# A change to a kernel

A Trainium2 kernel in raw Bass. Each change is traced through the code before it is run; then its result is given, and at the end why.

## The inputs

From the reference program:

~~~python
D_MODEL = 2048
BATCH = 1
SEQ = 256
DEPTH = 1
CHUNK = 64
PLE_DIM = 256
EPS = 1e-6
ATT_HEAD_DIM = 64
ATT_WIDTH = D_MODEL // 2
ATT_HEADS = ATT_WIDTH // ATT_HEAD_DIM
BAND_CHUNKS = 9
MAX_REL_DIST = 256
GLA_HEADS = 4
GLA_WIDTH = D_MODEL // 2
GLA_DV = GLA_WIDTH // GLA_HEADS
GLA_KEY_WIDTH = GLA_WIDTH // 2
GLA_DK = GLA_KEY_WIDTH // GLA_HEADS
GLA_GATE_RANK = 16
GLA_GATE_TAU = 16.0
MIX_WIDTH = ATT_WIDTH + GLA_WIDTH
IN_SPLITS = (ATT_WIDTH, ATT_WIDTH, ATT_WIDTH,
             GLA_KEY_WIDTH, GLA_KEY_WIDTH,
             GLA_WIDTH, GLA_WIDTH,
             GLA_GATE_RANK)
IN_PROJ_WIDTH = sum(IN_SPLITS)
D_FF = 5632
CONV_WIDTH = 3
HEAD_DIM = 64
A_Q_HEADS = 16
A_KV_HEADS = 4
A_GROUP = A_Q_HEADS // A_KV_HEADS
WINDOW = 128
B_HEADS = 16
BLOCK = 128
D_FF_2 = ((8 * D_MODEL // 3 + 255) // 256) * 256
A_Q_W = A_Q_HEADS * HEAD_DIM
A_KV_W = A_KV_HEADS * HEAD_DIM
B_W = B_HEADS * HEAD_DIM
IN_WIDTH = sum(IN_SPLITS_2)
_drawn_inputs = setup_inputs
def setup_inputs(seed=0):
    out = dict(first_inputs(seed))
    for name, value in second_inputs(seed + 1).items():
        if name != "x":
            out[name + "_2"] = value
    return out
def setup_inputs(seed=0):
    import zlib
    import numpy as np
    out = dict(_drawn_inputs(seed))
    spreads = {}
    factors = {'b_ffn_conv': 3.537,
     'norm_ple_w': 6.219,
     'norm_mix_g_2': 5.25,
     'sink_logits_2': 34.841,
     'norm_ffn_g_2': 4.071,
     'norm_final_g_2': 7.633}
    for name, (base, spread) in spreads.items():
        noise = np.random.default_rng([zlib.crc32(name.encode()), seed]).standard_normal(out[name].shape)
        drawn = base * np.exp(spread * noise) if base else spread * noise
        out[name] = __import__('jax').numpy.asarray(drawn.astype(out[name].dtype))
    for name, factor in factors.items():
        out[name] = (out[name] * factor).astype(out[name].dtype)
    return out
~~~

## The kernel

This version passes the check below. Parts that the changes do not touch are left out, as marked.

~~~python
from collections import namedtuple
from contextlib import ExitStack
import concourse.bass as bass
from concourse import mybir
F32 = mybir.dt.float32
F32R = mybir.dt.float32r
ACT = mybir.ActivationFunctionType
ALU = mybir.AluOpType
AXX = mybir.AxisListType.X
P = 128
T = 256
TB = T // P
# ... lines 13 to 16 left out
RING = 4
# ... lines 18 to 54 left out
C_UP2 = C_OUT2 + D // NT * 8
C_DOWN2 = C_UP2 + 2 * FF // NT * 8
A_IN1 = 1
A_OUT1 = A_IN1 + 6
A_UP1 = A_OUT1 + 2
A_DOWN1 = A_UP1 + 22
A_PROJ = A_DOWN1
A_PLE = A_PROJ + 2
A_IN2 = A_PLE + 2
A_BR = (A_IN2 + 9, A_IN2 + 8)
A_OUT2 = (A_BR[0] + 4, A_BR[1] + 4)
A_UP2 = (A_OUT2[0] + 2, A_OUT2[1] + 2)
A_DOWN2 = (A_UP2[0] + 11, A_UP2[1] + 11)
G_X1 = 0
G_Y1 = G_X1 + 8
G_F1 = G_Y1 + 4
G_P = G_F1 + 8
G_PLE = G_P + 1
G_X2 = G_PLE + 8
G_M2 = G_X2 + 8
G_F2 = G_M2 + 8
X_PLE, X_NORM = 0, 4
N_IN1, N_F1, N_PLE, N_END1, N_IN2, N_F2, N_END2 = range(7)
QG_COL, KG_COL, VG_COL = 0, GLA_KW, 2 * GLA_KW
QK_TILES = (4, 6, 7, 9)
V_TILES = (5, 8)
R_TILES = (10, 11)
GATE_SLOT, UP_SLOT, LOG_SLOT, DECAY_SLOT, GTURN_SLOT = 12, 15, 18, 24, 28
STATE_SLOT, ATTN_SLOT, OUT_SLOT, ROOT_SLOT = 33, 37, 41, 45
BAND_SLOTS = (51, 55, 59, 63, 70, 74, 83, 87)
SILU_SLOT = 91
W_TILE, S_TILE, IN2_TILES = 3, 9, 17
WINDOW_SLOTS = tuple(range(6, 38, 4))
STICK_TURN = 40
STICK_SLOTS = tuple(range(2, 34, 4))
TURN_IN, WEIGHTS, WEIGH = -2, 3, 4
TRIANGLE, STICK_WEIGH = 3, 4
def pair_at(starts, s):
    return starts.index(s) if s in starts else None
def banks(p):
    return 2 * (p % 2), 2 * (p % 2) + 1
def landed(n):
    return sum(2 if m < C_OUT1 and (m - C_IN1) // 8 in QK_TILES else 1 for m in range(n % RING, n + 1, RING))
def q_col(h):
    return QK_TILES[h // 4] * NT + h % 4 * HD
def k_col(h):
    return q_col(h) + NT // 2
def v_col(h):
    return V_TILES[h // 8] * NT + h % 8 * HD
Quad = namedtuple("Quad", "n half step j seven entry loads reused slots emptied rounded summed split opens ends")
def quads(stages, slots, between):
    made, loads, multiplied, rounded, summed, split = [], [0] * ENTRIES, 0, 0, 0, 0
    for first_half, orders, entry_of, at_end in stages:
        if made:
            multiplied, rounded, summed, split = [n + more for n, more in zip((multiplied, rounded, summed, split), between)]
        filled, at, behind = [0] * slots, 0, [0] * ENTRIES
        for half, order in enumerate(orders):
            sevens = [i for i, (_, seven) in enumerate(order) if seven]
            for i, (j, seven) in enumerate(order):
                places, emptied, e = [], [], entry_of(half * len(order) + i)
                if at_end and half == len(orders) - 1 and i == len(order) - 1:
                    at = slots - 4
                for size in ((3, 4) if seven else (4,)):
                    at = 0 if at + size > slots else at
                    places.append(at)
                    emptied.append(max(filled[at:at + size]))
                    for k in range(size):
                        filled[at + k] = multiplied + (k + 1 if seven else 2 * (k // 2 + 1))
                    multiplied += size
                    at += size
                loads[e] += 1
                group = sevens if seven else (0, len(order) - 1)
                made.append(Quad(len(made), first_half + half, i, j, seven, e, loads[e], behind[e], places, emptied,
                                 rounded, summed, split, i == group[0], i == group[-1]))
                behind[e] = split + 1
                rounded, split = rounded + (3 if seven else 1), split + (3 if seven else 1)
                summed += 3 if seven else 0
    return made
def multiplied_by(n):
    return sum(7 if q.seven else 4 for q in QUADS[:n + 1]) + (UP_BETWEEN[0] if n >= 2 * PER_HALF else 0)
# ... lines 135 to 141 stand in the diff
    if UP_SEVENS[it] == 1:
        return [(0, j) for j in (1, 2, 3, 4)] + [(0, 0), (1, 0)] + [(0, j) for j in (5, 6, 7)] + [(1, j) for j in range(1, 8)]
    return ([(0, j) for j in (2, 3, 4, 5)] + [(0, 0), (1, 0), (0, 6), (1, 2), (0, 1), (1, 1), (0, 7)]
            + [(1, j) for j in range(3, 8)])
def sevens_of(it):
    return [i for i in (4, 8) if i // 4 <= UP_SEVENS[it]]
def gate_whole(it):
    return (8, 9, 11)[UP_SEVENS[it]]
def sevens_ahead(it):
    return sum(UP_SEVENS[:it])
def merges_ahead(it):
    return 8 * len([n for n in UP_SEVENS[:it] if n])
def turned_bank(it):
    return 2 if any(UP_SEVENS[it + 1:it + 2]) else 0
ACT_STEPS = 5
SLOTS, ENTRIES = 11, 3
SUM_J = 9
PER_HALF = FKT // 2
EARLY, LATE = "8878787878787878787888", "8887878787878787878788"
ORDERS = [order_of(pattern, range(SUM_J), range(SUM_J, PER_HALF)) for pattern in (EARLY, LATE)]
UP_BETWEEN = (sum(UP_SEVENS), 1 + 2 * sum(UP_SEVENS), ACT_STEPS + 3 * sum(UP_SEVENS), 1 + 2 * sum(UP_SEVENS))
QUADS = quads(((0, (ORDERS[1], ORDERS[0]), lambda n: (0, 0, 1)[n] if n < 3 else (0, 2, 1)[n % 3], True),
               (2, (ORDERS[0], ORDERS[0]), lambda n: n if n < 2 else (2, 1, 0)[n % 3], False)), SLOTS, UP_BETWEEN)
QUADS1, QUADS2 = QUADS[:2 * PER_HALF], QUADS[2 * PER_HALF:]
LAST = QUADS1[-1]
UP_USED, UP_ROUNDED, UP_SUMMED, UP_SPLIT = multiplied_by(LAST.n), LAST.rounded + 1, LAST.summed, LAST.split + 1
UP_COPIED, UP_MERGED = 2, 16
SUM_ITS1, SUM_ITS2 = 5, 5
PIN_J = 13
SUM_GROUPS = (range(0, 1), range(1, 2), range(2, 5), range(5, SUM_J))
SCORES_FREE = 3 * P
SINK_FREE = SCORES_FREE + 4
NEG = -1e30
MASKED = -3e38
def pair(v, p):
    return v[p] if isinstance(v, tuple) else v
def two_blocks_kernel(nc, x, p, norm_mix_w, w_in, rel_bias, w_gate_up, b_gate, gla_norm_w, w_out, norm_ffn_w,
                      w_up, w_conv, b_conv, w_down, norm_ple_w, w_ple_gate, w_ple_proj, final_w,
                      norm_mix_g2, w_in2, sinks, w_bra, w_brb, w_out2, norm_ffn_g2, w_up2, w_down2, final_g2, out):
    ctx = ExitStack()
    with ctx:
        def sem(name):
            return ctx.enter_context(nc.semaphore(name))
        place = [nc.sbuf_base + (-nc.sbuf_base) % 64]
        def sb(name, shape, dt=F32, at=None):
            size = 4
            for n in shape[1:]:
                size *= n
            size += -size % 64
            if at is None:
                at = place[0]
                place[0] += size
            else:
                ends.append(at + size)
            return nc.alloc_sbuf_tensor_at(name, shape, dt, offset=at)
        ends = []
        vec = sb("vec", [P, 6 * KT + 4 * 2 * FKT])
        ss = sb("ss", [P, TB, 5])
        ssum = sb("ssum", [P, TB])
        nw = vec[:, 0:6 * KT].rearrange("p (n k) -> p n k", k=KT)
        cw = vec[:, 6 * KT:].rearrange("p (n k) -> p n k", k=2 * FKT)
        place[0] += -place[0] % 2048
        X = sb("X", [P, TB, D])
        stationary = place[0]
        A = sb("A", [P, KT, 2, T], F32R)
        AH, AL = A[:, :, 0, :], A[:, :, 1, :]
        WR = sb("WR", [P, RING, CHUNK_KT, NT])
        WH = sb("WH", [P, RING, CHUNK_KT, NT], F32R)
        WL = sb("WL", [P, RING, CHUNK_KT, NT], F32R)
        junk = sb("junk", [P, NT])
        ident = sb("ident", [P, P])
        neg_tri = sb("neg_tri", [P, P])
        neg_ones = sb("neg_ones", [P, P])
        neg_mask = sb("neg_mask", [P, P])
        smean = sb("smean", [P, TB])
        sroot = sb("sroot", [P, TB])
        inv = sb("inv", [P, 7, TB])
        base = place[0] + (-place[0]) % 512
        assert stationary % 2048 == 0 and base % 512 == 0
        P1 = sb("P1", [P, TB, R_TILES[0] * NT], at=base)
# ... lines 222 to 347 left out
        w_loaded = [sem(f"w_loaded{s}") for s in range(RING)]
        hi_done, lo_done, chunk_used = sem("hi_done"), sem("lo_done"), sem("chunk_used")
# ... lines 350 to 402 left out
        q_hi, q_sum, q_lo, q_used = sem("q_hi"), sem("q_sum"), sem("q_lo"), sem("q_used")
# ... lines 404 to 426 left out
        def sums_landed(q):
            n = [q.j in group for group in SUM_GROUPS].index(True)
# ... lines 429 to 443 left out
        def four(t, n):
            return t[:, n % RING:n % RING + 2].rearrange("p s k n -> p (s k) n")
# ... lines 446 to 453 left out
        def _(sp):
            def load(w, kt, cols, base, j, it=None, per=0):
                n = base + j
                first = it is None and n < RING
                at = n if it is None else n + per * it
                if not first:
                    sp.wait_ge(hi_done, at - RING + 1)
                    sp.wait_ge(lo_done, at - RING + 1)
                sp.dma_start(WR[:, n % RING], rows(w, kt, cols)).then_inc(w_loaded[n % RING], 16)
            def load_narrow(w, kt, cols, base, j, it, per):
                n = base + j
                sp.wait_ge(hi_done, n + per * it - RING + 1)
                sp.wait_ge(lo_done, n + per * it - RING + 1)
                sp.dma_start(WR[:, n % RING].rearrange("p a (b n) -> p (a b) n", n=T),
                             w[kt * P:(kt + 4) * P, cols].rearrange("(a p) n -> p a n", p=P)
                             ).then_inc(w_loaded[n % RING], 16)
            def tile(w, col, nk, base, j0, it=None, per=0, kt0=0):
                for q in range(nk // CHUNK_KT):
                    load(w, kt0 + CHUNK_KT * q, bass.ds(col, NT), base, j0 + q, it, per)
            def plain(w, base, n0, n1):
                with sp.Fori(n0, n1) as n:
                    tile(w, n * NT, KT, base, 0, n, 8)
            def load_x(n):
                cols = slice(n * T, (n + 1) * T)
                sp.dma_start(X[:, :, cols], x[:, cols].rearrange("(a p) n -> p a n", p=P)).then_inc(x_in[n], 16)
            load_x(0)
            sp.dma_start(WR[:, 0, 1], w_in[P:2 * P, QG1:QG1 + NT]).then_inc(w_loaded[0], 16)
            for n in range(1, KT // CHUNK_KT):
                load_x(n)
                load(w_in, CHUNK_KT * n, slice(QG1, QG1 + NT), C_IN1, n)
            def queries_and_keys(n, i):
                for q in range(KT // CHUNK_KT):
                    j = C_IN1 + 8 * n + q
                    sp.wait_ge(hi_done, j - RING + 1)
                    sp.wait_ge(lo_done, j - RING + 1)
                    for t, col in enumerate((QA1, KA1)):
                        cols = slice(col + i * (NT // 2), col + (i + 1) * (NT // 2))
                        sp.dma_start(WR[:, j % RING, :, t * (NT // 2):(t + 1) * (NT // 2)],
                                     rows(w_in, CHUNK_KT * q, cols)).then_inc(w_loaded[j % RING], 16)
            for n in range(1, GATE1 // NT):
                if n in QK_TILES:
                    queries_and_keys(n, QK_TILES.index(n))
                else:
                    col = (VA1 + V_TILES.index(n) * NT if n in V_TILES else
                           RG1 + R_TILES.index(n) * NT if n in R_TILES else QG1 + n * NT)
                    tile(w_in, col, KT, C_IN1 + 8 * n, 0)
            plain(w_out, C_OUT1, 0, D // NT)
            with sp.Fori(0, FF // NT) as n:
                for half in range(2):
                    for part in range(2):
                        for q in range(4):
                            load_narrow(w_up, 4 * q, bass.ds(n * NT + (part * FF + half * T), T), C_UP1,
                                        8 * half + 4 * part + q, n, 16)
            def load_sums(q):
                sp.dma_start(STA[:, q.j].rearrange("p h n -> p (h n)").bitcast(F32), sums_out[q.half // 2][q.j]
                             ).then_inc(sums_landed(q)[0], 16)
            def load_raw(w, q):
                if q.reused:
                    sp.wait_ge(q_lo, q.reused)
                sp.dma_start(raw_of(q)[:], rows(w, 2 * q.j, summed_columns(q.half, 0, 2))).then_inc(raw_in[q.entry], 16)
            sp.wait_ge(sums_stored, 16 * SUM_J)
            for q in QUADS1:
                if q.n == 2:
                    sp.wait_ge(chunk_used, C_DOWN1)
                if q.n == 4:
                    sp.wait_ge(h_lo, 1 + 2 * (FF // NT))
                load_raw(w_down, q)
                if 2 <= q.n < SUM_J + 2:
                    load_sums([s for s in QUADS1 if s.seven][q.n - 2])
                if q.half == 1 and q.step == 12:
                    sp.wait_ge(q_used, multiplied_by(PER_HALF + 8))
                    for n in range(2):
                        sp.wait_ge(hi_done, C_PROJ + n - RING + 1)
                        sp.wait_ge(lo_done, C_PROJ + n - RING + 1)
                        sp.dma_start(PWR[:, n], rows(w_ple_proj, 0, slice(n * NT, (n + 1) * NT))
                                     ).then_inc(w_loaded[n], 16)
            sp.wait_ge(q_used, multiplied_by(QUADS1[-2].n))
            for n in range(2, D // NT):
                load(w_ple_proj, 0, bass.ds(n * NT, NT), C_PROJ, n)
            plain(w_ple_gate, C_PLE, 0, D // NT)
            plain(w_in2, C_IN2, 0, 8704 // NT)
            with sp.Fori(0, D // NT) as n:
                tile(w_bra, n * NT, KT // 2, C_BR, 0, n, 8)
                tile(w_brb, n * NT, KT // 2, C_BR, 4, n, 8)
            plain(w_out2, C_OUT2, 0, D // NT)
            for it in range(FF // NT):
                for i, (a, j) in enumerate(up_order(it)):
                    load(w_up2, 2 * j, slice(a * FF + it * NT, a * FF + (it + 1) * NT), C_UP2 + 16 * it, i)
            sp.wait_ge(sums_stored, 16 * (SUM_J + SUM_ITS2))
            for q in QUADS2:
                n = q.n - QUADS2[0].n
                if n == 0:
                    sp.wait_ge(hi_done, C_DOWN2 - RING + 1)
                elif n == 1:
                    sp.wait_ge(hi_done, C_DOWN2 - 2)
                    sp.wait_ge(lo_done, C_DOWN2 - 2)
                if n == 3:
                    sp.wait_ge(hb_turned, 2 * (FF // NT))
                load_raw(w_down2, q)
                if n == 2:
                    sp.wait_ge(chunk_used, C_DOWN2)
                if 2 <= n < SUM_J + 2:
                    load_sums([s for s in QUADS2 if s.seven][n - 2])
            for ready, cols in ((scaled_act, slice(0, 2 * NT)), (scaled_dve, slice(2 * NT, D))):
                sp.wait_ge(ready, 2)
                sp.dma_start(out[0:P, cols], X[:, 0, cols]).then_inc(out_done, 16)
            for n, ready, count in ((0, scaled_act, 3), (3, scaled_dve, 3), (1, scaled_act, 4), (2, scaled_dve, 4)):
                sp.wait_ge(ready, count)
                sp.dma_start(out[P:T, n * NT:(n + 1) * NT], X[:, 1, n * NT:(n + 1) * NT]).then_inc(out_done, 16)
            sp.wait_ge(out_done, 16 * 6)
        @block.gpsimd
        def _(pool):
            pool.memset(ident[:], 0.0).then_inc(mask_step, 1)
            pool.wait_ge(mask_step, 1)
            pool.affine_select(out=ident[:], in_=ident[:], compare_op=ALU.not_equal, fill=1.0, base=0,
                               pattern=[[-1, P]], channel_multiplier=1).then_inc(masks, 1)
            pool.memset(tri_le[:], 1.0 / TAU).then_inc(mask_step, 1)
            pool.memset(tri_gt[:], 1.0 / TAU).then_inc(mask_step, 1)
            pool.memset(neg_tri[:], -1.0).then_inc(mask_step, 1)
            pool.memset(neg_mask[:], 0.0).then_inc(mask_step, 1)
            pool.wait_ge(mask_step, 5)
            pool.affine_select(out=neg_tri[:], in_=neg_tri[:], compare_op=ALU.is_ge, fill=0.0, base=0,
                               pattern=[[-1, P]], channel_multiplier=1).then_inc(masks, 1)
            pool.affine_select(out=neg_mask[:], in_=neg_mask[:], compare_op=ALU.is_ge, fill=NEG, base=-1,
                               pattern=[[1, P]], channel_multiplier=-1).then_inc(masks, 1)
            pool.affine_select(out=tri_le[:], in_=tri_le[:], compare_op=ALU.is_ge, fill=0.0, base=0,
                               pattern=[[1, P]], channel_multiplier=-1).then_inc(mask_step, 1)
            pool.affine_select(out=tri_gt[:], in_=tri_gt[:], compare_op=ALU.is_ge, fill=0.0, base=-1,
                               pattern=[[-1, P]], channel_multiplier=1).then_inc(mask_step, 1)
            pool.wait_ge(x_in[2], 16)
            for n, w in enumerate((norm_ffn_w, norm_ple_w, norm_mix_g2, norm_ffn_g2, final_w)):
                pool.dma_start(norm_rows[(n + 1) * KT:(n + 2) * KT, :], by_row(w)).then_inc(norms_in, 16)
            pool.dma_start(norm_rows[6 * KT:, :], by_row(gla_norm_w)).then_inc(norms_in, 16)
            for tap in range(3):
                pool.dma_start(conv_rows[:, tap], by_row(w_conv[tap])).then_inc(convs_in, 16)
            pool.dma_start(conv_rows[:, 3], by_row(b_conv)).then_inc(convs_in, 16)
            pool.wait_ge(mask_step, 7)
            pool.memset(tri_le[0:LOOK, LOOK:P], 0.0).then_inc(masks, 1)
            pool.memset(tri_gt[LOOK:P, 0:LOOK], 0.0).then_inc(masks, 1)
            pool.wait_ge(chunk_used, 3)
            pool.dma_start(WG[:], w_in[:, GATE1:GATE1 + RANK].rearrange("(k p) n -> p k n", p=P)).then_inc(gate_in, 16)
            for copy in range(6):
                pool.dma_start(wgu[copy * RANK:(copy + 1) * RANK, :], w_gate_up).then_inc(gla_in, 16)
            pool.dma_start(bgb[:], b_gate.partition_broadcast(P)).then_inc(gla_in, 16)
            pool.wait_ge(masks, 5)
            pool.memset(AT[:], 0.0).then_inc(at_zero, 1)
            for n in range(4):
                pool.wait_ge(chunk_used, 20 + 5 * n)
                heads = slice(4 * n, 4 * n + 4)
                pool.dma_start(BIAS[:, heads, :], bass.AP(tensor=rel_bias.tensor, offset=1 + 4 * n * (2 * MAX_REL + 1),
                                                          ap=[[1, P], [2 * MAX_REL + 1, 4], [1, 3 * P]])
                               ).then_inc(bias_in, 16)
            pool.wait_ge(at_zero, 1)
            pool.wait_ge(at_copied, 1)
            pool.affine_select(out=AT[:], in_=AT[:], compare_op=ALU.is_ge, fill=0.0, base=0,
                               pattern=[[0, TB * GLA_HEADS], [1, P]], channel_multiplier=-1).then_inc(at_masked, 1)
            pool.wait_ge(bias_in, 64)
            pool.memset(BIAS[0:LOOK, :, P:P + LOOK], MASKED).then_inc(bias_masked, 1)
            pool.wait_ge(inv_row_done, 1)
            for n in range(4 * (FF // NT)):
                pool.wait_ge(acc_free[n % 2], A_UP1 + n // 2 + 1)
                pool.tensor_tensor(U[:, n % 2], U[:, n % 2], wide(inv_row[:], [P, 2, T]), ALU.mult).then_inc(u_ready, 1)
                if n % 2 == 0 and 0 < n <= 2 * SUM_J:
                    j = n // 2 - 1
                    pool.wait_ge(sums_lo, j + 1)
                    if j:
                        pool.wait_ge(sums_stored, 16 * j)
                    pool.dma_start(sums_out[0][j], TRR[:, j % 2, 0:6 * P].bitcast(F32)).then_inc(sums_stored, 16)
            pool.wait_ge(q_used, multiplied_by([q.n for q in QUADS1 if q.j == PIN_J + 2][-1]))
            pool.dma_start(pin[:], p.rearrange("(a p) n -> p a n", p=P)).then_inc(p_fw_in, 16)
# ... lines 624 to 649 left out
        def _(pe):
            def chunk(H, L, kt, base, j, a, first, last, it=None, per=0, into=acc):
# ... lines 652 to 654 left out
                for k in range(CHUNK_KT):
# ... lines 656 to 659 left out
                    for tb in range(TB):
                        cols = slice(tb * P, (tb + 1) * P)
                        o, s = into[:, a, tb, :] if into is acc else into[:, tb, :], n % RING
# ... lines 663 to 903 left out
            def narrow_tile(j0, a, count, it=None, between=None):
                pe.wait_ge(acc_free[a], count if it is None else count + 2 * it)
                for q in range(4):
                    n = C_UP1 + j0 + q
                    pe.wait_ge(lo_done, (n if it is None else n + 16 * it) + 1)
                    high = WH[:, n % RING].rearrange("p a (b n) -> p (a b) n", n=T)
                    low = WL[:, n % RING].rearrange("p a (b n) -> p (a b) n", n=T)
# ... lines 911 to 1183 left out
            def with_sevens(it):
                order, places, turn_last = up_order(it), sevens_of(it), turn_h(it - 1, it == 1)
                pe.wait_ge(acc_free[0], A_UP2[0] + it)
                for i, (a, j) in enumerate(order):
                    if i in places:
                        s = places.index(i)
                        gate_up_seven(it, i, j, sevens_ahead(it) + s, s == 0, i == places[-1])
# ... lines 1191 to 1193 left out
            for it in range(1, FF // NT):
                if UP_SEVENS[it]:
# ... lines 1196 to 1221 left out
        def _(act):
            def hi(base, js, it=None, per=0):
                for j in js:
# ... lines 1225 to 1228 left out
                    act.wait_ge(w_loaded[n % RING], 16 * landed(n) if it is None
                                else 16 * landed(n) + 16 * (per // RING) * it)
                    if it is not None or n >= RING:
                        act.wait_ge(chunk_used, at - RING + 1)
                    act.activation(WH[:, n % RING], WR[:, n % RING], ACT.Copy).then_inc(hi_done, 1)
# ... lines 1234 to 1442 left out
            def roundings(q):
# ... lines 1444 to 1450 left out
                if q.seven:
                    for k in range(2):
                        t = q.slots[1] + 2 * k
                        act.wait_ge(q_sum, q.summed + 1 + 2 * k)
# ... lines 1455 to 1504 left out
            def ahead1(n):
                q = QUADS1[n]
                if n == 0:
                    act.wait_ge(lo_done, C_DOWN1)
                    act.wait_ge(chunk_used, C_DOWN1 - RING + 1)
# ... lines 1510 to 1649 left out
            def silu_of_gate(it):
                act.wait_ge(inv_ready, N_F2 + 1)
                if UP_SEVENS[it]:
# ... lines 1653 to 1655 left out
                for tb in range(TB):
                    gate = SG[:, tb, :] if UP_SEVENS[it] else acc[:, 0, tb, :]
                    s = act.activation(SG[:, tb, :], gate, ACT.Silu, scale=inv[:, N_F2, tb:tb + 1])
                s.then_inc(acc_free[0], 1)
            def hi_pair(n):
                for m in (n, n + 1):
                    act.wait_ge(w_loaded[m % RING], 16 * landed(m))
                act.wait_ge(chunk_used, n + 2 - RING)
                act.activation(four(WH, n)[:, 1:], four(WR, n)[:, 1:], ACT.Copy).then_inc(hi_done, 2)
            def hi_sums(k):
                for m in range(2):
                    act.wait_ge(q_sum, UP_SUMMED + ACT_STEPS + 3 * k + 1 + 2 * m)
                    act.activation(USH[:, 2 * m:2 * m + 2], USF[:, 2 * m:2 * m + 2], ACT.Copy).then_inc(q_hi, 1)
            def copy_up_p1(it):
                act.wait_ge(q_used, UP_USED + sevens_ahead(it + 1))
# ... lines 1671 to 1682 left out
            def up2(it, split, sums=0):
                base, places = C_UP2 + 16 * it, sevens_of(it)
                if UP_SEVENS[it] == 0:
# ... lines 1686 to 1688 left out
                    if it == 0:
                        act.wait_ge(q_sum, UP_SUMMED + ACT_STEPS)
                        act.activation(ASH[:], ASF[:], ACT.Copy).then_inc(q_hi, 1)
                    split(range(14, 16))
                elif UP_SEVENS[it] == 1:
# ... lines 1694 to 1698 left out
                else:
                    hi_pair(base + 8)
                    hi_sums(sevens_ahead(it) + 1)
# ... lines 1702 to 1706 left out
                if UP_SEVENS[it + 1]:
                    hi_pair(base + 20)
                    turned_h(it, sums)
                    hi_sums(sevens_ahead(it + 1))
# ... lines 1711 to 1754 left out
        def _(dve):
            def lo(base, js, it=None, per=0):
                for j in js:
# ... lines 1758 to 1762 left out
                    dve.tensor_tensor(WL[:, n % RING], WR[:, n % RING], WH[:, n % RING].bitcast(F32),
# ... lines 1764 to 2030 left out
            def remainders(q):
# ... lines 2032 to 2041 left out
                dve.tensor_tensor(sums[:, 0:2], raw[:, 1:3], wide(raw[:, 0:1], [P, 2, NT]), ALU.add).then_inc(q_sum, 1)
                dve.wait_ge(q_sum, q.summed + 1)
                dve.tensor_tensor(sums[:, 2], sums[:, 0], raw[:, 2], ALU.add).then_inc(q_sum, 1)
                dve.wait_ge(q_sum, q.summed + 2)
                dve.tensor_tensor(sums[:, 3], sums[:, 2], raw[:, 3], ALU.add).then_inc(q_sum, 1)
# ... lines 2047 to 2301 left out
            def gated_h(it):
                dve.wait_ge(chunk_used, C_UP2 + 16 + 16 * it)
                dve.wait_ge(acc_free[0], A_UP2[0] + it + 1)
                if UP_SEVENS[it]:
                    for tb in range(TB):
                        dve.tensor_tensor(HB[:, tb, :], acc[:, 1, tb, :], HB[:, tb, :], ALU.add).then_inc(merged, 1)
                for tb in range(TB):
                    if UP_SEVENS[it]:
                        dve.wait_ge(merged, UP_MERGED + merges_ahead(it) + 7 + tb)
                    up = HB[:, tb, :] if UP_SEVENS[it] else acc[:, 1, tb, :]
# ... lines 2312 to 2315 left out
                n, (p1, g) = merges_ahead(it), [HB[:, tb, :] for tb in range(TB)]
                q5, p7, p6 = [tp[:, k, :] for k in range(1, 4)]
                s0, s1 = [SG[:, tb, :] for tb in range(TB)]
                dve.wait_ge(p1_copied, UP_COPIED + n // 8 + 1)
                dve.tensor_tensor(g, p6, p1, ALU.add).then_inc(merged, 1)
                dve.wait_ge(chunk_used, C_UP2 + 16 * it + gate_whole(it))
                dve.wait_ge(acc_free[1], A_UP2[1] + it)
                dve.wait_ge(merged, UP_MERGED + n + 1)
                dve.tensor_tensor(s0, acc[:, 0, 0, :], g, ALU.subtract).then_inc(merged, 1)
                dve.wait_ge(merged, UP_MERGED + n + 2)
                dve.tensor_tensor(g, p7, g, ALU.add).then_inc(merged, 1)
                dve.tensor_tensor(s0, q5, s0, ALU.add).then_inc(merged, 1)
                dve.wait_ge(merged, UP_MERGED + n + 3)
                dve.tensor_tensor(s1, acc[:, 0, 1, :], g, ALU.subtract).then_inc(merged, 1)
                dve.wait_ge(merged, UP_MERGED + n + 5)
                dve.tensor_tensor(s1, q5, s1, ALU.add).then_inc(merged, 1)
            def sums_of_activations():
                dve.wait_ge(turned_lo, G_F2 + 2)
                whole = ASF[:].rearrange("p j (k t) -> p (j k) t", t=T)
                dve.tensor_tensor(whole, AH[:, 0:4, :].bitcast(F32), AL[:, 0:4, :].bitcast(F32), ALU.add).then_inc(q_sum, 1)
                a11, a21, a12, a22 = [ASF[:, :, k * P:(k + 1) * P] for k in range(4)]
                dve.wait_ge(q_sum, UP_SUMMED + 1)
                dve.tensor_tensor(a22, a21, a22, ALU.subtract).then_inc(q_sum, 1)
                dve.wait_ge(q_sum, UP_SUMMED + 2)
                dve.tensor_tensor(a21, a11, a21, ALU.subtract).then_inc(q_sum, 1)
                dve.wait_ge(q_sum, UP_SUMMED + 3)
                dve.tensor_tensor(a11, a22, a11, ALU.subtract).then_inc(q_sum, 1)
                dve.wait_ge(q_sum, UP_SUMMED + 4)
                dve.tensor_tensor(a12, a12, a11, ALU.add).then_inc(q_sum, 1)
            def sums_of_blocks(n, k):
                r = four(WR, n)
                for m in (n, n + 1):
                    dve.wait_ge(w_loaded[m % RING], 16 * landed(m))
                if k:
                    dve.wait_ge(q_used, UP_USED + k)
                at = ACT_STEPS + 3 * k
                dve.tensor_tensor(USF[:, 0:2], r[:, 1:3], wide(r[:, 0:1], [P, 2, NT]), ALU.add).then_inc(q_sum, 1)
                dve.wait_ge(q_sum, UP_SUMMED + at + 1)
                dve.tensor_tensor(USF[:, 2], USF[:, 0], r[:, 2], ALU.add).then_inc(q_sum, 1)
                dve.wait_ge(q_sum, UP_SUMMED + at + 2)
                dve.tensor_tensor(USF[:, 3], USF[:, 2], r[:, 3], ALU.add).then_inc(q_sum, 1)
            def lo_pair(n):
                dve.wait_ge(hi_done, n + 2)
                dve.tensor_tensor(four(WL, n)[:, 1:], four(WR, n)[:, 1:], four(WH, n)[:, 1:].bitcast(F32),
                                  ALU.subtract).then_inc(lo_done, 2)
            def lo_sums(k):
                for m in range(2):
                    dve.wait_ge(q_hi, UP_ROUNDED + 2 * k + m + 2)
                    dve.tensor_tensor(USL[:, 2 * m:2 * m + 2], USF[:, 2 * m:2 * m + 2],
                                      USH[:, 2 * m:2 * m + 2].bitcast(F32), ALU.subtract).then_inc(q_lo, 1)
            def turned_h(it):
                for b in range(2):
                    dve.wait_ge(hb_hi, 2 * it + b + 1)
                    cols = slice(it * 4 + 2 * b, it * 4 + 2 * b + 2)
                    dve.tensor_tensor(BL[:, cols, :].rearrange("p a t -> p (a t)"), tp[:, turned_bank(it) + b, :],
                                      BH[:, cols, :].bitcast(F32).rearrange("p a t -> p (a t)"),
                                      ALU.subtract).then_inc(hb_lo, 1)
            def make_sums(it, n):
                a11, a21, a12, a22 = [SR[:, 0:n, k * P:(k + 1) * P] for k in range(3, 7)]
                n = 4 * (SUM_J + it)
                dve.tensor_tensor(a22, a21, a22, ALU.subtract).then_inc(sums_made, 1)
                dve.wait_ge(sums_made, n + 1)
                dve.tensor_tensor(a21, a11, a21, ALU.subtract).then_inc(sums_made, 1)
                dve.wait_ge(sums_made, n + 2)
                dve.tensor_tensor(a11, a22, a11, ALU.subtract).then_inc(sums_made, 1)
                dve.wait_ge(sums_made, n + 3)
                dve.tensor_tensor(a12, a12, a11, ALU.add).then_inc(sums_made, 1)
            def up2(it, split, sums=0):
                base = C_UP2 + 16 * it
                if UP_SEVENS[it] == 0:
                    split(range(8, 12))
                    if it == 0:
                        sums_of_activations()
                    split(range(12, 16))
                    if it == 0:
                        dve.wait_ge(q_hi, UP_ROUNDED + 1)
                        dve.tensor_tensor(ASL[:], ASF[:], ASH[:].bitcast(F32), ALU.subtract).then_inc(q_lo, 1)
                elif UP_SEVENS[it] == 1:
                    split(range(8, 13))
                    gate_sums(it)
# ... lines 2396 to 2403 stand in the diff
                    split(range(14, 16))
                split(range(16, 20))
                gated_h(it)
                if UP_SEVENS[it + 1]:
                    k = sevens_ahead(it + 1)
                    sums_of_blocks(base + 20, k)
                    lo_pair(base + 20)
                    turned_h(it)
                    lo_sums(k)
# ... lines 2413 to 2421 stand in the diff
                    dve.tensor_tensor(BL[:, s1, P:T], SR[:, 0:sums, 6 * P:], BH[:, s1, P:T].bitcast(F32), ALU.subtract)
                    dve.tensor_tensor(SRR[:, 0:sums, 3 * P:6 * P], SR[:, 0:sums, 3 * P:6 * P], high.bitcast(F32),
                                      ALU.subtract).then_inc(sums_lo, 1)
            for it in range(FF // NT - 1):
                up2(it, lambda js: lo(C_UP2 + 16 * it, js), max(0, min(2, SUM_J - 2 * it)))
            def weight(n):
                dve.wait_ge(sk_fg_in, 32)
                dve.wait_ge(squared, 8 * N_END2 + 2 * (n + 1))
                xs = X[:, :, n * NT:(n + 1) * NT]
                dve.tensor_tensor(xs, xs, wide(fw2[:, None, n * NT:(n + 1) * NT], [P, TB, NT]),
                                  ALU.mult).then_inc(weighted, 1)
            it = FF // NT - 1
            lo(C_UP2 + 16 * it, range(8, 16))
            remainders(QUADS2[0])
            gated_h(it)
            remainders(QUADS2[1])
            turned_h(it)
            for q in QUADS2[2:]:
                remainders(q)
                behind(q)
                if q.half == 3 and q.step in (11, 13):
                    weight((q.step - 11) // 2)
            sums_of_half, _ = summands(3)
            def add_last(tb, n):
                dve.wait_ge(rows_done, 2 * tb + n + 1)
                xs = x_slice(3, tb, n)
                dve.tensor_tensor(xs, sums_of_half[tb][n], xs, ALU.add).then_inc(last_added, 1)
            dve.wait_ge(merged, merged_ahead(3) + 8)
            add_last(0, 0)
            add_last(0, 1)
            add_last(1, 0)
            for tb in range(TB):
                if tb:
                    add_last(1, 1)
                    dve.wait_ge(last_added, 4)
                    xs = X[:, tb, D - T:]
                    dve.scalar_tensor_tensor(merge2[:, 0:T], xs, 1.0, xs, ALU.mult, ALU.mult,
                                             accum_out=ss[:, tb, 4:5]).then_inc(late_square, 1)
                    dve.wait_ge(late_square, 1)
                dve.wait_ge(squared, 8 * N_END2 + 6 + 2 * tb)
                dve.tensor_reduce(ssum[:, tb:tb + 1], ss[:, tb, :], AXX, ALU.add).then_inc(sums, 1)
                dve.wait_ge(sums, N_END2 + 1 + tb)
                dve.tensor_scalar(smean[:, tb:tb + 1], ssum[:, tb:tb + 1], 1.0 / D, EPS, ALU.mult,
                                  ALU.add).then_inc(mean, 1)
                dve.wait_ge(root, N_END2 + 1 + tb)
                dve.reciprocal(inv[:, N_END2, tb:tb + 1], sroot[:, tb:tb + 1]).then_inc(inv_ready, 1)
                dve.wait_ge(inv_ready, N_END2 + 1 + tb)
                xs = X[:, tb, 3 * NT:]
                dve.scalar_tensor_tensor(xs, xs, inv[:, N_END2, tb:tb + 1], fw2[:, 3 * NT:], ALU.mult,
                                         ALU.mult).then_inc(scaled_dve, 1)
                xs = X[:, tb, 2 * NT:3 * NT]
                dve.scalar_tensor_tensor(xs, xs, inv[:, N_END2, tb:tb + 1], fw2[:, 2 * NT:3 * NT], ALU.mult,
                                         ALU.mult).then_inc(scaled_dve, 1)
_NAMES = ['x', 'p', 'norm_mix_w', 'w_in', 'att_rel_bias', 'w_gla_gate_up', 'b_gla_gate', 'gla_norm_w', 'w_out',
          'norm_ffn_w', 'w_ffn_up', 'w_ffn_conv', 'b_ffn_conv', 'w_ffn_down', 'norm_ple_w', 'w_ple_gate',
          'w_ple_proj', 'final_norm_w', 'norm_mix_g_2', 'w_in_2', 'sink_logits_2', 'w_branch_a_2', 'w_branch_b_2',
          'w_out_2', 'norm_ffn_g_2', 'w_ffn_in_2', 'w_ffn_down_2', 'norm_final_g_2']
def kernel(**inputs):
    import numpy as _np
    import concourse.bacc as _bacc
    from concourse import mybir as _mybir
    from concourse.bass_utils import run_bass_kernel_spmd as _run
    nc = _bacc.Bacc("TRN2", target_bir_lowering=False, num_devices=1)
    arrays, args = {}, []
    for name in _NAMES:
        a = _np.ascontiguousarray(inputs[name])
        while a.ndim > 1 and a.shape[0] == 1:
            a = a[0]
        arrays[f"in_{name}_dram"] = a
        args.append(nc.dram_tensor(f"in_{name}_dram", a.shape, _mybir.dt.from_np(a.dtype), kind="ExternalInput").ap())
    args.append(nc.dram_tensor("out_0_dram", (T, D), F32, kind="ExternalOutput").ap())
    two_blocks_kernel(nc, *args)
    r = _run(nc, [arrays], core_ids=[0])
    return r.results[0]["out_0_dram"].reshape(1, T, D)
~~~

## The check

Each version is built for the chip and then run in the instruction-level simulator with its race detector on. The run must end, and the outputs must be finite and agree with the reference within bounds. A version can fail by a data race, a semaphore race, a deadlock, NaN or inf, wrong values, a read of memory that it has not written, or a refusal by the build. The simulator fills memory that was never written with NaN and refuses most reads of bytes that still belong to an earlier tile.

## Change 1, to the kernel above

~~~diff
--- before.py
+++ after.py
@@ -135,7 +135,7 @@
 def order_of(pattern, sevens, eights):
     sevens, eights = iter(sevens), iter(eights)
     return [(next(sevens), True) if c == "7" else (next(eights), False) for c in pattern]
-UP_SEVENS = (0, 1, 1, 1, 1, 2, 2, 2, 2, 0, 0)
+UP_SEVENS = (0, 2, 2, 2, 2, 2, 2, 2, 2, 0, 0)
 def up_order(it):
     if UP_SEVENS[it] == 0:
         return [(a, j) for a in range(2) for j in range(8)]
@@ -538,6 +538,9 @@
             plain(w_out2, C_OUT2, 0, D // NT)
             for it in range(FF // NT):
                 for i, (a, j) in enumerate(up_order(it)):
+                    if i - RING in sevens_of(it):
+                        k = sevens_ahead(it) + sevens_of(it).index(i - RING)
+                        sp.wait_ge(q_sum, UP_SUMMED + ACT_STEPS + 3 * k + 3)
                     load(w_up2, 2 * j, slice(a * FF + it * NT, a * FF + (it + 1) * NT), C_UP2 + 16 * it, i)
             sp.wait_ge(sums_stored, 16 * (SUM_J + SUM_ITS2))
             for q in QUADS2:
@@ -2396,8 +2399,8 @@
                     split(range(13, 16))
                 else:
                     k = sevens_ahead(it) + 1
+                    lo_pair(base + 8)
                     sums_of_blocks(base + 8, k)
-                    lo_pair(base + 8)
                     lo_sums(k)
                     split(range(10, 14))
                     gate_sums(it)
@@ -2413,9 +2416,10 @@
                 else:
                     split(range(20, 22))
                     turned_h(it)
+                split([22])
                 if sums:
                     make_sums(it, sums)
-                split(range(22, 24))
+                split([23])
                 if sums:
                     s1, high = slice(it * 4, it * 4 + 2 * sums, 2), SRR[:, 0:sums, 0:3 * P]
                     dve.wait_ge(sums_hi, SUM_J + it + 1)
~~~

### Trace

1. The hunks in order.
 - `UP_SEVENS` goes from (0,1,1,1,1,2,2,2,2,0,0) to (0,2,2,2,2,2,2,2,2,0,0). It feeds `UP_BETWEEN`, `QUADS`, `sevens_ahead`, `merges_ahead`, `gate_whole`, `turned_bank` and the `up2` branches of ACT and DVE.
 - SP: before the load at i = seven index + RING, a new wait on `q_sum`.
 - DVE `up2`, two-seven branch: `lo_pair(base + 8)` now precedes `sums_of_blocks(base + 8, k)`.
 - DVE tail: `split(range(22, 24))` becomes `split([22])` before `make_sums` and `split([23])` after it.

2. Counts. The sum of sevens goes from 12 to 16. `UP_BETWEEN` becomes (16, 33, 53, 33). `quads` offsets the second stage by these, and `multiplied_by` adds `UP_BETWEEN[0]`, so the down projection follows. `merges_ahead` counts tiles having sevens, 8 each: still 8 tiles. `turned_bank(it)` tests only non-zero, so it is unchanged. The printed constants derive from the tuple.

3. Tile shapes. For two sevens, `up_order` is (0,2),(0,3),(0,4),(0,5),(0,0),(1,0),(0,6),(1,2),(0,1),(1,1),(0,7), then (1,3)…(1,7): 16 entries, each block once. `sevens_of` gives [4, 8]. Positions 4,5 hold the pair j=0 and 8,9 the pair j=1. Gate blocks end at position 10, so `gate_whole` = 11. That branch already serves tiles 5 to 8. Is tile 1 special there? `turn_h(it - 1, it == 1)` depends on it, not on the count, but its body is left out. `ASF` holds A blocks 0:4, thus j = 0 and 1 (two blocks each), so a seven with j=1 has its activation sums.

4. The new SP wait. With k the seven's index, it asks `q_sum >= UP_SUMMED + 5 + 3k + 3`. `sums_of_blocks` increments three times per k, following 5 from `sums_of_activations`, so the third sum of seven k meets it. For i = 8 (seven at 4), the load overwrites slot 0 (base is a multiple of 4 provided C_UP2 is). Position 4 is slot 0, position 5 slot 1. The sums read `four(WR, n)`, all of slots 0 and 1; the last sum reads `r[:, 3]`, in slot 1. The load at 8 writes slot 0, the load at 9 slot 1, behind it on SP. So the wait orders both loads after the sums: this answers the question that `lo_pair` first would otherwise raise, because `load` waits only on `hi_done` and `lo_done`.

5. Is `four(WR, n)[:, 1:]` leaving block 0 unsplit a concern? Only three of four blocks are rounded; block 0 is read by `sums_of_blocks` alone, and the new wait covers that. In the old order `lo_done` followed the sums' issue on DVE.

6. Deadlock from the wait? For seven at position 8, the load at i = 12 of the same tile waits for `sums_of_blocks(base + 8, k)`. DVE reaches that before needing chunk 12: it runs `lo_pair(base + 8)`, the sums, `lo_sums`, then `split(range(10, 14))`. `lo_pair` needs `hi_done >= base + 10`, fed by ACT's `hi_pair(base + 8)`, which the printed line puts before `hi_sums(sevens_ahead(it) + 1)`. `hi_pair` waits `w_loaded` of 8 and 9 and `chunk_used >= base + 6`, that is positions 4 and 5 multiplied.
 - Those products belong to seven k-1, whose `lo_sums` ran at the previous tile's end.
 - `sums_of_blocks` at k waits `q_used >= UP_USED + k`, meaning seven k-1 finished; PE needs nothing from seven k for that.
 - For position 4 the load at i = 8 waits for the sums issued in the preceding `up2` at `base + 20`, which, beside their `q_used` wait for k > 0, need loads 4 and 5 of the tile. SP loads those earlier. No cycle.

7. `lo_pair` before the sums: it writes WL slots 0 and 1 for base+8, whose earlier content was positions 4, 5. Who orders that overwrite? `hi_done >= n + 2` comes from `hi_pair`, which waited `chunk_used >= n + 2 - RING`, so both earlier chunks were used. The moved call reads WR after `hi_done`, hence after `w_loaded`. It does not depend on the sums. Closed by `act.wait_ge(chunk_used, n + 2 - RING)`.

8. Does that chunk_used count imply `q_used` for seven k-1, and is `USF` overwritten safely? `sums_of_blocks` keeps its own `q_used` wait, which covers PE. But `USF` is also read by `hi_sums` on ACT and `lo_sums` on DVE; PE's finishing seven k-1 follows both. Closed by `dve.wait_ge(q_used, UP_USED + k)`.

9. Tail split. Chunk 22 is position 6 of the next tile, 23 position 7. With `split([22])` unconditional, then `make_sums`, then `split([23])`, the lo order remains 22, 23. Does ACT need `lo_done` of 23 before `sums_made`? ACT's rounding of the sums follows `make_sums`, which now comes earlier relative to 23, so ACT needs less. Conversely, `split([23])` waits for `hi_done` of 23 on ACT; if ACT rounds the sums before chunk 23, `make_sums` has already been issued, so that order works too. Before the final wait `sums_hi`, DVE has done all. `make_sums` reads `SR` after what the earlier branch wrote; its first operation has no printed wait. Formerly two splits did not separate it either: it stood between `turned_h` and `split(range(22, 24))`? No: in the diff's context `if sums: make_sums` already preceded the split, so now it comes one chunk later.

10. Correction to step 9: `make_sums` is delayed by chunk 22 and not advanced. So the question is whether ACT waits for `sums_made` before rounding chunk 22. ACT's tail after `hi_sums(sevens_ahead(it + 1))` is left out. If ACT's sums rounding preceded `hi` of 22, `split([22])` on DVE would wait for `hi_done` while ACT waited for `sums_made`: a deadlock. ACT's `up2` is unchanged, and its `turned_h(it, sums)` takes `sums` and is called right after `hi_pair(base + 20)`, before chunk 22. It evidently copies the turned blocks into `SR`; whether it also awaits `sums_made` is not printed. But `hi_sums` after it feeds `lo_sums`, and DVE runs `lo_sums(k)` before `make_sums` in either version. If `turned_h` awaited `sums_made`, the passing version would already hang at `lo_sums`, since `hi_sums` would be behind it. So the ACT rounding lies after `hi_sums`, in the hidden lines, either side of 22.

11. PSUM: gate and up banks, `SG` and `HB` in tiles 1 to 4. `gated_h` and `silu_of_gate` test truth of `UP_SEVENS`, so only timing shifts; `gate_sums` waits `chunk_used >= C_UP2 + 16*it + 11`. DVE issues it after `split(range(10, 14))`, so position 10 is split first. ACT's hidden `copy_up_p1(it)` waits `UP_USED + sevens_ahead(it + 1)`, both sevens. `sums` is non-zero for it 0 to 4, so tiles 1 to 4 now combine two sevens with `make_sums`, a combination not run before on DVE, though the tail is separate from the branch.

12. Forecast. Every printed count follows the tuple, and the riskiest new access, the WR reload beneath the delayed sums, is closed by `sp.wait_ge(q_sum, UP_SUMMED + ACT_STEPS + 3 * k + 3)`. The leftover risk is a hang at `split([22])` against ACT's unprinted tail. A pass is the likelier result.

Verdict before the run: it passes the check (chance of passing: 73 in 100).

### Result

The version passed the check. It also gave the right result on a Trainium2 chip.

## Why change 1 passed

A near version failed with a data race:

~~~text
RaceCondition: Single-core race (core 0)
WRITE(WR_54) without proper synchronization with prior op READ(WR_54) which is DVE instruction #1693, but this WRITE is only synchronized with DVE instructions through #1692. The current op is SDMA packets on HWDGE queue of SP (qSPDynamicHW) engines 0,1,2,3,4,5,6,7,8,9,10,11,12,13,14,15 (#661 on engine 0).
Prior Instruction I-19917 : DVE TensorTensor wait:S[q_used]>=231 out=[dt.float32@USF_135_set:[[2048, 128], [1, 1024]]] in=[dt.float32@WR_54_set+512:[[4096, 128], [1, 1024]], dt.float32@WR_54_set:[[4096, 128], [0, 2], [1, 512]]] op=AluOpType.add  update:S[q_sum]++1
[cut]
~~~

From that version to this one:

~~~diff
--- before.py
+++ after.py
@@ -539,4 +539,7 @@
             for it in range(FF // NT):
                 for i, (a, j) in enumerate(up_order(it)):
+                    if i - RING in sevens_of(it):
+                        k = sevens_ahead(it) + sevens_of(it).index(i - RING)
+                        sp.wait_ge(q_sum, UP_SUMMED + ACT_STEPS + 3 * k + 3)
                     load(w_up2, 2 * j, slice(a * FF + it * NT, a * FF + (it + 1) * NT), C_UP2 + 16 * it, i)
             sp.wait_ge(sums_stored, 16 * (SUM_J + SUM_ITS2))
~~~

The place most easily broken is the reuse of the `WR` slots that a seven sums. In the two-seven branch `lo_pair(base + 8)` now comes before `sums_of_blocks(base + 8, k)`. `load` refills a slot once `hi_done` and `lo_done` reach `at - RING + 1`. For position 12 that is base + 9, and `lo_pair` alone raises `lo_done` to base + 10, while the sums have still to read the raw blocks. In the kernel above the sums stood ahead of `lo_pair` on DVE, so `lo_done` came behind their reads.

The near version lacked only the added SP wait. Its message shows a DMA write to `WR_54` against a DVE add reading blocks 0 to 2 and waiting for `q_used>=231`. `UP_USED` is 2 × (9 × 7 + 13 × 4) = 230, so k = 1: the second seven of tile 1, at position 8. The write was ordered only through #1692, likely the `lo_pair` subtraction just ahead.

The wait `UP_SUMMED + ACT_STEPS + 3 * k + 3` is met by the third sum, which waits for the second, which waits for the first. The rule, from code and message: a refill must wait for the last compute reader on each engine to complete, as by that reader's own increment or, as in the kernel above, that of a compute instruction behind it on the same engine.

The trace in hindsight. The forecast was right. Steps 4 and 5 decided it: `load` tests only `hi_done` and `lo_done`, and the new wait covers the reads of both slots.

Step 2's "The printed constants derive from the tuple", which step 12 repeats as "Every printed count follows the tuple", is too broad. `UP_USED`, `UP_ROUNDED`, `UP_SUMMED` and `UP_SPLIT` come from `QUADS1`, which `UP_BETWEEN` does not shift, and `UP_COPIED` and `UP_MERGED` are literals. The slip is harmless, since they are the offsets to which the code adds `sevens_ahead` and `merges_ahead`.

Step 9 is false where it says `make_sums` "now comes earlier relative to 23": it precedes chunk 23 in both versions and only moves behind chunk 22. Step 10 corrects this.

Step 10 rests on the left-out ACT tail, and its `SR` copy is a guess; its argument from `hi_sums` and `lo_sums` holds. Step 6's "PE needs nothing from seven k for that" rests on left-out PE lines. The pass settles the feared hang at `split([22])` and the new mix of two sevens with `make_sums` in tiles 1 to 4; step 12 named no second fault beyond that hang.

To carry over. When a change moves the instruction whose semaphore frees a ring slot ahead of another reader of that slot, check that the refill also waits for that reader's last increment, and that the reader can reach it without needing the refilled chunk.
